# A change to a kernel

A Trainium2 kernel in Tile. Each change is traced through the code before it is run; then its result is given, and at the end why.

## The inputs

From the reference program:

~~~python
D_MODEL = 1024
BATCH = 1
SEQ = 2048
DEPTH = 2
CTX_LEN = 256
GRID_W = 64
HG_HEADS = 4
HG_DK = 64
HG_DV = 64
HG_W = HG_HEADS * HG_DV
MLA_HEADS = 4
MLA_NOPE = 128
MLA_ROPE = 64
MLA_DV = 128
MLA_Q_RANK = 256
MLA_KV_RANK = 128
MLA_QK = MLA_NOPE + MLA_ROPE
MLA_W = MLA_HEADS * MLA_DV
MLA_SCALE = MLA_QK ** -0.5
GLA_HEADS = 4
GLA_DK = 32
GLA_DV = 64
GLA_GATE_RANK = 16
GLA_TAU = 16.0
GLA_W = GLA_HEADS * GLA_DV
MIX_W = HG_W + MLA_W + GLA_W
CHUNK = 64
Q_BLOCK = 128
ROPE_BASE = 10000.0
ROPE_FREQS = MLA_ROPE // 4
NORM_EPS = 1e-6
FORGET_MIN = 1e-6
DEEPNORM_ALPHA = (2 * DEPTH) ** 0.25
DEEPNORM_BETA = (8 * DEPTH) ** -0.25
IN_SPLITS = (HG_HEADS * HG_DK, HG_HEADS * HG_DK, HG_HEADS * HG_DK, HG_W, HG_W,
             MLA_Q_RANK, MLA_KV_RANK, MLA_ROPE, MLA_W,
             GLA_HEADS * GLA_DK, GLA_HEADS * GLA_DK, GLA_W, GLA_GATE_RANK, GLA_GATE_RANK, GLA_W)
IN_W = sum(IN_SPLITS)
kernel_name = "hymba_hgrn2_mla_gla_prefix_trunk"
F32 = jnp.float32
def setup_inputs(seed: int = 0) -> dict:
    key = jax.random.key(seed)
    ks = jax.random.split(key, 19)
    def nrm(k, shape, s):
        return jax.random.normal(k, shape, F32) * s
    D = D_MODEL
    return {
        "x": nrm(ks[0], (BATCH, SEQ, D), 1.0),
        "c": nrm(ks[1], (BATCH, D), 1.0),
        "ctx": nrm(ks[2], (BATCH, CTX_LEN, D), 1.0),
        "c_ctx": nrm(ks[3], (D,), 1.0),
        "w_mod": nrm(ks[4], (DEPTH, D, 3 * D), 0.5 * D ** -0.5),
        "b_mod": nrm(ks[5], (DEPTH, 3 * D), 0.02),
        "w_in": nrm(ks[6], (DEPTH, D, IN_W), D ** -0.5),
        "w_out": nrm(ks[7], (DEPTH, MIX_W, D), DEEPNORM_BETA * MIX_W ** -0.5),
        "ln_g": 1.0 + nrm(ks[8], (DEPTH, D), 0.02),
        "ln_b": nrm(ks[9], (DEPTH, D), 0.02),
        "hg_lb_logits": nrm(ks[10], (DEPTH, 2, HG_HEADS * HG_DK), 0.5),
        "hg_norm_g": 1.0 + nrm(ks[11], (DEPTH, HG_DV), 0.02),
        "mla_q_norm_g": 1.0 + nrm(ks[12], (DEPTH, MLA_Q_RANK), 0.02),
        "mla_kv_norm_g": 1.0 + nrm(ks[13], (DEPTH, MLA_KV_RANK), 0.02),
        "mla_w_uq": nrm(ks[14], (DEPTH, MLA_Q_RANK, MLA_HEADS * MLA_QK), MLA_Q_RANK ** -0.5),
        "mla_w_ukv": nrm(ks[15], (DEPTH, MLA_KV_RANK, MLA_HEADS * (MLA_NOPE + MLA_DV)),
                          MLA_KV_RANK ** -0.5),
        "gla_w_a2": nrm(ks[16], (DEPTH, 2, GLA_GATE_RANK, GLA_HEADS * GLA_DK),
                         GLA_GATE_RANK ** -0.5),
        "gla_b_a": nrm(ks[17], (DEPTH, 2, GLA_HEADS * GLA_DK), 0.1),
        "gla_norm_g": 1.0 + nrm(ks[18], (DEPTH, GLA_DV), 0.02),
    }
def setup_inputs(seed=0):
    import zlib
    import numpy as np
    out = dict(_drawn_inputs(seed))
    spreads = {}
    factors = {'ctx': 8.0,
     'c_ctx': 8.0,
     'b_mod': 8.0,
     'hg_lb_logits': 8.0,
     'hg_norm_g': 8.0,
     'mla_q_norm_g': 8.0,
     'mla_kv_norm_g': 8.0,
     'mla_w_uq': 8.0,
     'mla_w_ukv': 3.131,
     'gla_w_a2': 6.224,
     'gla_b_a': 8.0,
     'gla_norm_g': 8.0}
    for name, (base, spread) in spreads.items():
        noise = np.random.default_rng([zlib.crc32(name.encode()), seed]).standard_normal(out[name].shape)
        drawn = base * np.exp(spread * noise) if base else spread * noise
        out[name] = __import__('jax').numpy.asarray(drawn.astype(out[name].dtype))
    for name, factor in factors.items():
        out[name] = (out[name] * factor).astype(out[name].dtype)
    return out
~~~

## The kernel

This version passes the check below. Parts that the changes do not touch are left out, as marked.

~~~python
from contextlib import ExitStack
import concourse.bass as bass
import concourse.tile as tile
from concourse import mybir
from concourse.masks import make_identity
F32 = mybir.dt.float32
F32R = mybir.dt.float32r
U8 = mybir.dt.uint8
AF = mybir.ActivationFunctionType
ALU = mybir.AluOpType
AX = mybir.AxisListType
PSUM = bass.MemoryType.PSUM
DRAM = bass.MemoryType.DRAM
P = 128
D = 1024
KD = D // P
CTX = 256
NCT = CTX // P
DEPTH = 2
TCOLS = 1024
NCOLS = 2016
ALPHA = float((2 * DEPTH) ** 0.25)
SCALE = float(192.0 ** -0.5)
EPS = 1e-6
FMIN = 1e-6
SEG = 128
def view(ap, offset, dims, parts=None):
    pd = list(ap.ap[0])
    if parts is not None:
        pd[1] = parts
    return bass.AP(ap.tensor, ap.offset + offset, [pd] + [list(d) for d in dims])
class Route:
    def __init__(self, make, *groups):
        self.pools = {}
        for tags in groups:
            pool = make()
            for t in tags.split():
                self.pools[t] = pool
    def tile(self, shape, dtype, tag=None, bufs=1, name=None):
        return self.pools[tag or name].tile(shape, dtype, tag=tag or name, bufs=bufs, name=name)
class Trunk:
    def __init__(self, ctx, tc, io, nlat):
        self.tc = tc
        self.nc = tc.nc
        self.io = io
        self.nlat = nlat
        self.nt = CTX + nlat
        self.ntiles = self.nt // P
        self.cpool = ctx.enter_context(tc.tile_pool(name="cpool", bufs=1))
        self.npool = 0
        self.dpool = ctx.enter_context(tc.tile_pool(name="dpool", bufs=1, space=DRAM))
        self.constants()
    def pool(self, ctx, psum=False):
        self.npool += 1
        kw = dict(space=PSUM) if psum else {}
        return ctx.enter_context(self.tc.tile_pool(name=f"pool{self.npool}", bufs=1, reuse_waits="tile", **kw))
    def split(self, hi, lo, src, hi_eng="act", lo_eng="dve"):
        nc = self.nc
        if hi_eng == "act":
            nc.scalar.copy(hi, src)
        else:
            nc.vector.tensor_copy(hi, src)
        if lo_eng == "pool":
            nc.gpsimd.tensor_tensor(lo, src, hi, op=ALU.subtract)
        else:
            nc.vector.tensor_tensor(lo, src, hi, op=ALU.subtract)
    def rsqrt(self, pool, v, n, name):
        r = pool.tile([P, n], F32, tag=name, name=name)
        self.nc.gpsimd.tensor_tensor(r, v, self.mhalf[:, :n], op=ALU.pow)
        return r
    def constants(self):
        nc, io, c = self.nc, self.io, self.cpool
        self.ident = c.tile([P, P], F32, name="ident")
        make_identity(nc, self.ident)
        self.mhalf = c.tile([P, 8], F32, name="mhalf")
        nc.vector.memset(self.mhalf, -0.5)
        self.mask = c.tile([P, 6, 64], U8, name="mask")
        with self.tc.tile_pool(name="cm", bufs=1) as cm:
            mf = cm.tile([P, 6, 64], F32, name="mf")
            nc.sync.dma_start(out=mf, in_=io["lmask"])
            nc.vector.tensor_copy(self.mask, mf)
    def scratch(self, l):
        d, c, nt = self.dpool, self.cpool, self.nt
        S = {}
        S["scT"] = c.tile([P, KD, 2], F32, name=f"scT{l}")
        S["shT"] = c.tile([P, KD, 2], F32, name=f"shT{l}")
        S["gate"] = d.tile([2, D], F32, name=f"gate{l}")
        S["F"] = d.tile([P, 2, 3, nt], F32, name=f"dF{l}")
        S["K"] = d.tile([P, 2, 2, nt], F32, name=f"dK{l}")
        S["GK"] = d.tile([P, nt], F32, name=f"dGK{l}")
        S["Q"] = d.tile([P, 3, nt], F32, name=f"dQ{l}")
        S["nat"] = d.tile([nt, 1536], F32, name=f"dnat{l}")
        S["cqT"] = d.tile([P, 2, nt], F32, name=f"dcq{l}")
        S["kT"] = d.tile([P, 2, nt], F32, name=f"dkT{l}")
        S["kN"] = d.tile([P, self.ntiles, P], F32, name=f"dkN{l}")
        S["sb"] = d.tile([P, self.ntiles, 2, 3, 64], F32, name=f"dsb{l}")
        S["y"] = d.tile([nt, D], F32, name=f"dy{l}")
        return S
    def silu_columns(self):
        nc, io, c = self.nc, self.io, self.cpool
        cs = c.tile([P, 2, KD], F32, name="cs")
        nc.sync.dma_start(out=cs[:, 0], in_=io["c"][0].rearrange("(k p) -> p k", p=P))
        nc.sync.dma_start(out=cs[:, 1], in_=io["c_ctx"].rearrange("(k p) -> p k", p=P))
        self.sc = c.tile([P, KD, 2], F32, name="sc")
        nc.scalar.activation(self.sc.rearrange("p k i -> p i k"), cs, AF.Sigmoid)
        nc.vector.tensor_mul(self.sc, self.sc, cs.rearrange("p i k -> p k i"))
    def mod_first(self, S, R, ps, first):
        nc, io = self.nc, self.io
        pm = [ps.tile([2, 512], F32, tag="pj", bufs=4, name="pm") for _ in range(4)]
        for k in range(KD):
            w = R.tile([P, 2 * D], F32, tag=("hh", "hl")[k % 2], bufs=4, name="wmod")
# ... lines 112 to 116 left out
        bm = R.tile([P, 24], F32, name="bmc")
        nc.sync.dma_start(out=bm, in_=io["bmod_cols"])
        row = R.tile([2, 2 * D], F32, tag="srow", name="mrow")
        pt = ps.tile([P, 2 * KD, 2], F32, tag="tz", name="pmt")
# ... lines 121 to 129 left out
    def mod_rest(self, S0, S1, R, bm0):
        nc, io = self.nc, self.io
        sr = R.tile([P, 2, D], F32, tag="srow", name="srow")
        nc.sync.dma_start(out=sr[:, 0], in_=io["c"].to_broadcast([P, D]))
        nc.sync.dma_start(out=sr[:, 1], in_=io["c_ctx"].unsqueeze(0).to_broadcast([P, D]))
        for i in range(2):
            for n in range(0, D, 512):
                sg = R.tile([P, 512], F32, tag="wmt", bufs=3, name="sgr")
                nc.scalar.activation(sg, sr[:, i, n:n + 512], AF.Sigmoid)
                nc.vector.tensor_mul(sr[:, i, n:n + 512], sr[:, i, n:n + 512], sg)
        mc = R.tile([P, 32, 2], F32, name="mc")
        b3 = bm0.unsqueeze(2)
        yield
        for j in range(32):
            mp = R.tile([P, 2, 2], F32, tag="mp", bufs=2, name="mp")
            ni = 2 if j < 24 else 1
            for n in range(2):
                cs = slice(n * 512, (n + 1) * 512)
                w = R.tile([P, 512], F32, tag="wmt", bufs=3, name="wmt")
                nc.sync.dma_start(out=w, in_=io["w_modT"][j * P:(j + 1) * P, cs])
                jk = R.tile([P, 512], F32, name="jkm")
# ... lines 151 to 160 left out
        bm = R.tile([P, 24], F32, name="bmd")
# ... lines 162 to 166 left out
        gc = R.tile([P, KD], F32, name="gcol")
# ... lines 168 to 170 left out
    def lower_bounds(self, S):
        nc, c = self.nc, self.cpool
        lg = c.tile([P, DEPTH, 4], F32, name="lg")
        nc.sync.dma_start(out=lg, in_=self.io["lb_cols"])
        mx = c.tile([P, 4], F32, name="lmx")
# ... lines 176 to 183 left out
        lb = c.tile([P, 4], F32, name="lb")
# ... lines 185 to 187 left out
        oml = c.tile([P, 4], F32, name="oml")
        nc.vector.tensor_scalar(oml, lb, -1.0, 1.0, op0=ALU.mult, op1=ALU.add)
        S["lb"], S["oml"] = lb, oml
    def gate_weights(self, l, S, R):
        nc, io, c = self.nc, self.io, self.cpool
        raw = R.tile([96, 2, P], F32, tag="jk", name="wa2r")
        nc.sync.dma_start(out=raw, in_=io["w_a2"][l])
        S["wa2"] = c.tile([96, 2, P], F32R, tag="wa2", name=f"wa2{l}")
        nc.vector.tensor_copy(S["wa2"], raw)
        nc.vector.tensor_tensor(S["wa2"][64:96], raw[64:96], S["wa2"][64:96], op=ALU.subtract)
        S["ba"] = c.tile([P, 2], F32, tag="ba", name=f"ba{l}")
        nc.sync.dma_start(out=S["ba"], in_=io["ba_cols"][l])
    def latent_weights(self, l, S, R, ps):
        nc, io, c = self.nc, self.io, self.cpool
        uq = R.tile([P, 4, 256], F32, tag="xt", bufs=3, name="uq")
        nc.sync.dma_start(out=uq, in_=io["uqT"][l].rearrange("h d r -> d h r"))
        uk = R.tile([P, 4, P], F32, tag="stg", bufs=4, name="uk")
        nc.scalar.dma_start(out=uk, in_=io["ukT"][l].rearrange("h d r -> d h r"))
        ur = R.tile([P, 2, 256], F32, tag="stg", bufs=4, name="ur")
        nc.scalar.dma_start(out=ur, in_=io["uqr"][l].rearrange("(b p) n -> p b n", p=P))
        S["mh"] = c.tile([P, 2, 4, P], F32R, tag="mh", name=f"mh{l}")
        S["ml"] = c.tile([P, 2, 4, P], F32R, tag="ml", name=f"ml{l}")
        for b in range(2):
            pw = ps.tile([P, 4, P], F32, tag="tr", bufs=2, name="pw")
# ... lines 212 to 214 left out
        S["urh"] = c.tile([P, 2, 256], F32R, tag="urh", name=f"urh{l}")
        S["url"] = c.tile([P, 2, 256], F32R, tag="url", name=f"url{l}")
        self.split(S["urh"], S["url"], ur)
        S["uv"] = c.tile([P, 4, P], F32, tag="uv", name=f"uv{l}")
        nc.sync.dma_start(out=S["uv"], in_=io["uv"][l].rearrange("r (h d) -> r h d", h=4))
    def xrows(self, l, t):
        if l > 0:
            return self.xs[t * P:(t + 1) * P, :]
        if t < NCT:
            return self.io["ctx"][0][t * P:(t + 1) * P, :]
        return self.io["x"][0][(t - NCT) * P:(t - NCT + 1) * P, :]
    def project(self, l, S, after):
        nc, io = self.nc, self.io
        with ExitStack() as ctx:
            R = Route(lambda: self.pool(ctx), "hh hl", "stg gcat gq gkv",
# ... lines 230 to 243 left out
            else:
                pad = R.tile([P, 64 * 64], F32, name="pad")
# ... lines 246 to 255 left out
            for nm, n in (("gcat", 512), ("gq", 256), ("gkv", 128)):
                S[nm] = R.tile([P, n], F32, name=nm)
# ... lines 258 to 289 left out
    GROUPS = ([(TCOLS + 1536, 224), (TCOLS + 1760, 256)] + [(256 * g, 256) for g in range(4)]
              + [(TCOLS + 256 * g, 256) for g in range(6)])
    NGROUP = len(GROUPS)
    def group_weights(self, l, R, g, first=False):
        nc = self.nc
        c0, n = self.GROUPS[g]
        wsrc = self.io["w_in"][l].rearrange("(k p) n -> p k n", p=P)
        wh = R.tile([P, KD, 256], F32R, tag="wh", bufs=2, name="wh")
        wl = R.tile([P, KD, 256], F32R, tag="wl", bufs=2, name="wl")
        for kk in range(2):
            w = R.tile([P, 4, 256], F32, tag="wraw", bufs=3, name="wraw")
            ks = slice(4 * kk, 4 * kk + 4)
            nc.sync.dma_start(out=w[:, :, :n], in_=wsrc[:, ks, c0:c0 + n])
            self.split(wh[:, ks, :n], wl[:, ks, :n], w[:, :, :n])
        return wh, wl
    def normed_pair(self, l, S, R, ps, pr, plain=False):
# ... lines 306 to 308 left out
        for j in range(2):
            xt = R.tile([P, D], F32, tag="xt", bufs=3, name="xt")
            nc.sync.dma_start(out=xt, in_=self.xrows(l, 2 * pr + j))
            st = R.tile([P, 2, 6], F32, tag="st", bufs=2, name="st")
            for i in range(2):
                nc.vector.bn_stats(st[:, i, :], xt[:, i * 512:(i + 1) * 512])
            mv = R.tile([P, 2], F32, tag="mv", bufs=2, name="mv")
            nc.vector.bn_aggr(mv, st)
            ve = R.tile([P, 1], F32, tag="ve", bufs=2, name="ve")
# ... lines 318 to 321 left out
        hf = R.tile([P, KD, 256], F32, tag="hf", bufs=2, name="hf")
        for kp in range(KD // 2):
            pt = ps.tile([P, 2, 2, P], F32, tag="tr", bufs=2, name="pt")
# ... lines 325 to 337 left out
    def modulate(self, S, hf, pr):
        who = 1 if 2 * pr < NCT else 0
        for k in range(KD):
            self.nc.scalar.activation(hf[:, k, :], hf[:, k, :], AF.Identity,
                                      bias=S["shT"][:, k, who:who + 1], scale=S["scT"][:, k, who:who + 1])
    def split_pair(self, R, hf):
        hh = R.tile([P, KD, 256], F32R, tag="hh", bufs=4, name="hh")
        hl = R.tile([P, KD, 256], F32R, tag="hl", bufs=4, name="hl")
        for k in range(0, KD, 4):
            ks = slice(k, k + 4)
            self.split(hh[:, ks], hl[:, ks], hf[:, ks], hi_eng="dve")
        return hh, hl
    def group(self, l, S, R, ps, g, w, h, pairs):
# ... lines 351 to 353 left out
        def natural(pr):
            pj = ps.tile([P, 2, 256], F32, tag="pj", bufs=4, name="pj")
            for j in range(2):
                tk = slice(j * P, (j + 1) * P)
                for k in range(KD):
                    for a, b in ((0, 0), (0, 1), (1, 0)):
                        nc.tensor.matmul(pj[:, j, :n], h[pr][a][:, k, tk], w[b][:, k, :n],
                                         start=(k == 0 and a + b == 0), stop=(k == KD - 1 and a == 1))
            return pj
        def transposed(pr):
            pj = ps.tile([P, 2, 256], F32, tag="pj", bufs=4, name="pj")
            for j in range(2):
                cs = slice(j * P, (j + 1) * P)
                for k in range(KD):
                    for a, b in ((0, 0), (1, 0), (0, 1)):
                        nc.tensor.matmul(pj[:, j, :], w[b][:, k, cs], h[pr][a][:, k, :],
                                         start=(k == 0 and a + b == 0), stop=(k == KD - 1 and b == 1))
            return pj
        def stage():
            return R.tile([P, 2, 256], F32, tag="stg", bufs=4, name="stg")
        if g == 0:
            xs = R.tile([P, 2, 3, 256], F32, tag="gxs", name="gxs")
# ... lines 376 to 423 left out
    def rope(self, pool, out, src, t, per_tile):
# ... lines 425 to 427 left out
        tbl = pool.tile([P, 2, 2, 64], F32, tag="ropt", bufs=2, name="ropt")
# ... lines 429 to 431 left out
        def table(c):
            return tbl[:, c, 0:nt, :] if per_tile else tbl[:, c, 0:1, :].to_broadcast([P, n, 64])
        ta = pool.tile([P, 4, 64], F32, tag="ropa", name="ropa")
        tb = pool.tile([P, 4, 64], F32, tag="ropb", name="ropb")
# ... lines 436 to 444 left out
    def rms(self, pool, pj, n, tag):
        nc = self.nc
        jk = pool.tile([P, 256], F32, tag="jk", name="jk")
        ss = pool.tile([P, 2], F32, tag="ss", bufs=2, name="ss")
        for j in range(2):
            nc.scalar.activation(jk[:, :n], pj[:, j, 0:n], AF.Square, accum_out=ss[:, j:j + 1])
        nc.vector.tensor_scalar(ss, ss, 1.0 / n, EPS, op0=ALU.mult, op1=ALU.add)
        return self.rsqrt(pool, ss, 2, tag)
    def key_latents(self, S, pp, ps, pj, pr, xs):
# ... lines 454 to 456 left out
        cn = pp.tile([P, 2, P], F32, tag="ltn", bufs=2, name="ltn")
# ... lines 458 to 460 left out
        kd = pp.tile([P, 2, 2, 64], F32, tag="lkd", bufs=2, name="lkd")
# ... lines 462 to 466 left out
        zh = pp.tile([P, 2, 32], F32R, tag="zh", name="zh")
        zn = pp.tile([P, 2, 96], F32, tag="zn", bufs=2, name="zn")
# ... lines 469 to 472 left out
        pt = ps.tile([P, 4, P], F32, tag="tr", bufs=2, name="ptl")
        pz = ps.tile([96, 2, P], F32, tag="tz", name="pz")
# ... lines 475 to 478 left out
        tt = pp.tile([P, 4, P], F32, tag="ltt", bufs=2, name="ltt")
        nc.scalar.copy(tt, pt)
        zaT = pp.tile([96, 256], F32R, tag="zaT", name="zaT")
        nc.scalar.copy(zaT, pz.rearrange("p j n -> p (j n)"))
        px = ps.tile([P, 2, 256], F32, tag="px", name="px")
# ... lines 484 to 486 left out
        tk = slice(pr * 256, pr * 256 + 256)
        nc.sync.dma_start(out=S["kT"][:, :, tk], in_=tt.rearrange("p (c j) n -> p c (j n)", c=2))
        nc.scalar.dma_start(out=S["kN"][:, t:t + 2, :], in_=cn)
    def query_latents(self, S, pp, ps, pj, pr):
        nc = self.nc
        r = self.rms(pp, pj, 256, "rsq")
        cn = pp.tile([P, 2, 256], F32, tag="lqn", name="lqn")
# ... lines 494 to 496 left out
        pt = ps.tile([P, 2, 2, P], F32, tag="tr", bufs=2, name="ptl")
# ... lines 498 to 500 left out
        tt = pp.tile([P, 2, 256], F32, tag="ltt", bufs=2, name="ltt")
        nc.scalar.copy(tt, pt.rearrange("p b j n -> p b (j n)"))
        nc.scalar.dma_start(out=S["cqT"][:, :, pr * 256:pr * 256 + 256], in_=tt)
    def gla_decay(self, S, pp, xs, pairs):
        nc = self.nc
        n = len(pairs)
        for d in range(2):
            x = xs[:, d, :n, :]
            a = pp.tile([P, 3, 256], F32, tag="gab", name="gab")[:, :n, :]
# ... lines 510 to 516 left out
    def head_rows(self, h):
        e, s = divmod(h, 4)
        if s < 2:
            return slice(s * P + 64 * e, s * P + 64 * e + 64), slice(64 * e, 64 * e + 64), s, h
        r = 64 * e + 32 * (s - 2)
        return slice(2 * P + r, 2 * P + r + 32), slice(r, r + 32), 2, h
    def chunk_products(self, rp, rps, kT, vt, name):
        nc = self.nc
        pk = rps.tile([P, 3, P], F32, tag="mi", name="pk")
        for b in range(3):
            nc.tensor.transpose(pk[:, b, :], kT[:, b, :], self.ident)
        kn = rp.tile([P, 3 * P], F32, tag="kn", bufs=2, name="kn")
        nc.scalar.copy(kn, pk.rearrange("p b n -> p (b n)"))
        pu = rps.tile([P, 2, 512], F32, tag="R", name=name)
        for h in (0, 1, 4, 5, 2, 3, 6, 7):
            ksl, rows, blk, vb = self.head_rows(h)
            for c in range(2):
                cs = slice(64 * c, 64 * c + 64)
                nc.tensor.matmul(pu[rows, c, blk * 64:blk * 64 + 64], kn[cs, ksl],
                                 vt[cs, vb * 64:vb * 64 + 64], start=True, stop=True,
                                 tile_position=(64 * c, rows.start))
        return pu
    def back_states(self, S, rp, rps):
        nc = self.nc
        st = rp.tile([P, 3, 64], F32, tag="sf", bufs=4, name="stb")
        nc.vector.memset(st, 0.0)
        for t in list(range(NCT))[::-1] + list(range(NCT, self.ntiles))[::-1]:
            tk = slice(t * P, (t + 1) * P)
            f = rp.tile([P, 1 + 3 * SEG], F32, tag="fa", bufs=2, name="bf")
            nc.gpsimd.memset(f[:, 0:1], 0.0)
            nc.sync.dma_start(out=f[:, 1:].rearrange("p (b n) -> p b n", b=3), in_=S["F"][:, 1, :, tk])
            k = rp.tile([P, 3, SEG], F32, tag="ka", bufs=2, name="bk")
            nc.scalar.dma_start(out=k[:, 0:2, :], in_=S["K"][:, 1, :, tk])
            nc.scalar.dma_start(out=k[:, 2, :], in_=S["GK"][:, tk])
            vt = rp.tile([P, 512], F32, tag="vg", bufs=2, name="bv")
            nc.sync.dma_start(out=vt, in_=S["nat"][tk, 0:512])
            pe = rp.tile([P, 3 * SEG], F32, tag="qa", name="bpe")
            nc.vector.tensor_tensor_scan(pe, f[:, 0:3 * SEG], self.reset, 0.0, op0=ALU.mult, op1=ALU.max)
            tt = rp.tile([P, 3, SEG // 64], F32, tag="btt", bufs=2, name="btt")
# ... lines 556 to 558 left out
            nc.vector.tensor_tensor(kf, kf, pe, op=ALU.mult)
            pu = self.chunk_products(rp, rps, k, vt, "pub")
            for c in (1, 0):
                nc.scalar.dma_start(out=S["sb"][:, t, c], in_=st)
                nst = rp.tile([P, 3, 64], F32, tag="sf", bufs=4, name="stb")
                for b in range(3):
                    nc.vector.scalar_tensor_tensor(
                        out=nst[:, b, :], in0=st[:, b, :], scalar=tt[:, b, c:c + 1],
                        in1=pu[:, c, b * 64:b * 64 + 64], op0=ALU.mult, op1=ALU.add)
                st = nst
            yield
    def recur(self, l, S, rp, rps):
# ... lines 571 to 573 left out
        st = rp.tile([P, 3, 64], F32, tag="sf", bufs=4, name="stf")
        nc.vector.memset(st, 0.0)
        for t in range(self.ntiles):
            tk = slice(t * P, (t + 1) * P)
            need = l < DEPTH - 1 or t >= NCT
            fa = rp.tile([P, 2, 3, SEG], F32, tag="fa", bufs=2, name="fa")
            nc.sync.dma_start(out=fa, in_=S["F"][:, :, :, tk])
            ka = rp.tile([P, 2, 3, SEG], F32, tag="ka", bufs=2, name="ka")
            for d in range(2):
                nc.scalar.dma_start(out=ka[:, d, 0:2, :], in_=S["K"][:, d, :, tk])
                nc.scalar.dma_start(out=ka[:, d, 2, :], in_=S["GK"][:, tk])
            vt = rp.tile([P, 1024], F32, tag="vg", bufs=2, name="vg")
            nv = 1024 if need else 512
            nc.sync.dma_start(out=vt[:, :nv], in_=S["nat"][tk, 0:nv])
            if need:
                qs = self.qs[t % 2]
                nc.sync.dma_start(out=qs[:, 0:2 * SEG].rearrange("p (b n) -> p b n", b=2), in_=S["Q"][:, 0:2, tk])
                for e in range(2):
                    for i in range(2):
                        r = 64 * e + 32 * i
                        nc.sync.dma_start(out=view(qs[r:r + 32], 2 * SEG + 64 * i, [[SEG, 2], [1, 64]]),
                                          in_=S["Q"][r:r + 32, 2, tk].rearrange("p (c n) -> p c n", c=2))
                sbt = rp.tile([P, 2, 3, 64], F32, tag="sbt", bufs=2, name="sbt")
                nc.scalar.dma_start(out=sbt, in_=S["sb"][:, t])
                qa = rp.tile([P, 2, L4], F32, tag="qa", name="qa")
                for d in range(2):
                    nc.vector.tensor_tensor(qa[:, 1 - d, 0:2 * SEG], qs[:, 0:2 * SEG],
                                            fa[:, d, 0:2, :].rearrange("p b n -> p (b n)"), op=ALU.mult)
                    pat = [[SEG, 2], [64, 2], [1, 64]]
                    nc.vector.tensor_tensor(view(qa[:, 1 - d], 2 * SEG, pat), view(qs[:], 2 * SEG, pat),
                                            view(fa[:, d, 2], 0, [[64, 2], [0, 2], [1, 64]]), op=ALU.mult)
                ksum = rp.tile([P, 3, SEG], F32, tag="km", bufs=2, name="ksum")
                nc.vector.tensor_tensor(ksum, ka[:, 0], ka[:, 1], op=ALU.add)
                acc = rp.tile([P, 2, 256], F32, tag="acc", bufs=2, name="acc")
            ta = fa
            for lv in range(-1, 6):
                c = 1 if lv < 0 else 1 << lv
                if need:
                    if lv < 0:
                        km = ksum
                    else:
                        km = rp.tile([P, 3, SEG], F32, tag="km", bufs=2, name="km")
                        nc.scalar.copy(km.rearrange("p b (a d c) -> p (b a) d c", d=2, c=c),
                                       view(ka[:], 0, [[2 * c, L3 // (2 * c)], [L3 + c, 2], [1, c]]))
                    self.level_scores(rps, km, qs if lv < 0 else qa, c, lv, acc)
                if lv < 0:
                    continue
                nb = L3 // (2 * c)
# ... lines 622 to 648 left out
                tn = rp.tile([P, 2, 3, SEG // (2 * c)], F32, tag=f"t{lv}", name=f"t{lv}")
                nc.vector.tensor_tensor(tn.rearrange("p d b n -> p (d b n)"), view(tap, 0, [[2, 2 * nb]]),
                                        view(tap, 1, [[2, 2 * nb]]), op=ALU.mult)
                ta = tn
            pu = self.chunk_products(rp, rps, ka[:, 0], vt, "puf")
            sts = []
            for c in range(2):
                sts.append(st)
                nst = rp.tile([P, 3, 64], F32, tag="sf", bufs=4, name="stf")
                for b in range(3):
                    nc.vector.scalar_tensor_tensor(
                        out=nst[:, b, :], in0=st[:, b, :], scalar=ta[:, 0, b, c:c + 1],
                        in1=pu[:, c, b * 64:b * 64 + 64], op0=ALU.mult, op1=ALU.add)
                st = nst
            if need:
                self.chunk_outputs(S, rp, rps, t, acc, qa, vt, sbt, sts)
            yield
    def level_scores(self, rps, km, q, c, lv, acc):
        nc = self.nc
        pa = rps.tile([P, 2, 512], F32, tag="R", name="pa")
        for sl in range(3):
            n = 128 if sl == 2 else 64
            for ch in range(2):
                tk = ch * 64
                o = sl * SEG + ch * n
                for e in range(2):
                    rows = slice(64 * e, 64 * e + 64)
                    if lv < 0:
                        mv = q[rows, o:o + n]
                    else:
                        mv = view(q[rows], o, [[2 * c, n // (2 * c)], [4 * SEG + c, 2], [1, c]])
                    nc.tensor.matmul(pa[64 * ch:64 * ch + 64, e, sl * 64:sl * 64 + n],
                                     km[rows, sl, tk:tk + 64], mv, start=True, stop=True,
                                     tile_position=(64 * e, 64 * ch))
        if lv < 0:
            nc.scalar.copy(acc, pa[:, :, 0:256])
        else:
            nc.vector.copy_predicated(
                acc.rearrange("p e (s i) -> p e s i", i=64),
                self.mask[:, lv, :].unsqueeze(1).unsqueeze(1).to_broadcast([P, 2, 4, 64]),
                pa[:, :, 0:256].rearrange("p e (s i) -> p e s i", i=64))
    def chunk_outputs(self, S, rp, rps, t, acc, qa, vt, sbt, sts):
        nc = self.nc
        for c in range(2):
            hs = slice(64 * c, 64 * c + 64)
            nc.scalar.copy(self.abd[hs, :, hs], acc[hs].rearrange("p e (s i) -> p (e s) i", i=64))
        po = rps.tile([P, 2, 512], F32, tag="R", name="po")
        for h in range(8):
            e, sl = divmod(h, 4)
            nc.tensor.matmul(po[:, e, sl * 64:sl * 64 + 64], self.abd[:, h, :], vt[:, h * 64:h * 64 + 64],
                             start=(sl == 0), stop=False, skip_group_check=True)
        for c in range(2):
            hs = slice(64 * c, 64 * c + 64)
            for sl in range(4):
                b = min(sl, 2)
                o = sl * SEG + 64 * c if sl < 2 else 2 * SEG + SEG * c + 64 * (sl - 2)
                for d in range(2):
                    for e in range(2):
                        rows = slice(64 * e, 64 * e + 64)
                        sv = sbt[rows, c, b, :] if d == 0 else sts[c][rows, b, :]
                        nc.tensor.matmul(po[hs, e, sl * 64:sl * 64 + 64], qa[rows, d, o:o + 64], sv,
                                         start=False, stop=(d == 1 and sl == 3), skip_group_check=True,
                                         tile_position=(64 * e, 64 * c))
        o = rp.tile([P, 512], F32, tag="o", bufs=2, name="o")
        nc.scalar.copy(o.rearrange("p (e n) -> p e n", e=2), po[:, :, 0:256])
        sq = rp.tile([P, 512], F32, tag="sq", name="sq")
        nc.vector.tensor_mul(sq, o, o)
        ss = rp.tile([P, 8], F32, tag="rss", bufs=2, name="rss")
        nc.vector.tensor_reduce(ss, sq.rearrange("p (h d) -> p h d", d=64), axis=AX.X, op=ALU.add)
        nc.vector.tensor_scalar(ss, ss, 1.0 / 64, EPS, op0=ALU.mult, op1=ALU.add)
        r = self.rsqrt(rp, ss, 8, "rrs")
        o3 = o.rearrange("p (h d) -> p h d", d=64)
        nc.vector.tensor_tensor(o3, o3, r.unsqueeze(2).to_broadcast([P, 8, 64]), op=ALU.mult)
        nc.vector.tensor_mul(o, o, vt[:, 512:1024])
        nc.sync.dma_start(out=S["y"][t * P:(t + 1) * P, 0:512], in_=o)
    def query_group(self, S, ap, aps, t):
        nc = self.nc
        G = {}
        cq = ap.tile([P, 2, 256], F32, tag="cq", bufs=2, name="cq")
        nc.sync.dma_start(out=cq, in_=S["cqT"][:, :, t * P:t * P + 256])
        ch = ap.tile([P, 2, 256], F32R, tag="cqh", name="cqh")
        cl = ap.tile([P, 2, 256], F32R, tag="cql", name="cql")
        self.split(ch, cl, cq)
        G["qh"], G["ql"] = [], []
        for hp in range(2):
            qh = ap.tile([P, 2, 256], F32R, tag="qh", bufs=4, name="qh")
            ql = ap.tile([P, 2, 256], F32R, tag="ql", bufs=4, name="ql")
            pq = aps.tile([P, 2, 256], F32, tag="mi", name="pq")
# ... lines 737 to 747 left out
        for j in range(2):
            pr = aps.tile([P, 256], F32, tag="mi", name="pr")
# ... lines 750 to 755 left out
            qn = ap.tile([P, 4, 2, 64], F32, tag="qn", name="qn")
# ... lines 757 to 762 left out
            pt = aps.tile([P, 4, P], F32, tag="mi", name="ptq")
            for h in range(4):
                nc.tensor.transpose(pt[:, h, :], qn[:, h].rearrange("p i f -> p (i f)"), self.ident)
            rh = ap.tile([P, 4, P], F32R, tag="rh", bufs=3, name="rh")
            rl = ap.tile([P, 4, P], F32R, tag="rl", bufs=3, name="rl")
# ... lines 768 to 771 left out
    def attend(self, S, K, ap, aps, G, t, j):
# ... lines 773 to 775 left out
        tk = slice(j * P, (j + 1) * P)
        mg = ap.tile([P, 512], F32, tag="mg", bufs=2, name="mg")
        nc.sync.dma_start(out=mg, in_=S["nat"][t * P:(t + 1) * P, 1024:1536])
        ym = ap.tile([P, 512], F32, tag="ym", bufs=2, name="ym")
        for hp in range(2):
            pexp, rinv = [], []
            for i in range(2):
                h = 2 * hp + i
                sx = ap.tile([P, self.nt], F32, tag="sx", bufs=3, name="sx")
                mx = ap.tile([P, 8], F32, tag="mx", bufs=2, name="mx")
                nb = 0
                for s in range(0, nk, 512):
                    n = min(512, nk - s)
                    pss = aps.tile([P, 512], F32, tag="s", bufs=2, name="pss")
# ... lines 790 to 798 left out
                nm = ap.tile([P, 1], F32, tag="nm", bufs=2, name="nm")
# ... lines 800 to 804 left out
                sm = ap.tile([P, 1], F32, tag="sm", bufs=4, name="sm")
                nc.scalar.activation(sx[:, :nk], sx[:, :nk], AF.Exp, bias=nm, accum_out=sm)
                ri = ap.tile([P, 1], F32, tag="ri", bufs=4, name="ri")
# ... lines 808 to 810 left out
            oc = aps.tile([P, 256], F32, tag="oc", name="oc")
            def weigh(kc, ph, pl):
                for c in range(2):
                    ks = slice((kc + c) * P, (kc + c + 1) * P)
                    nc.tensor.matmul(oc, K["cnh"][:, ks], ph[:, c, :], start=(kc + c == 0), stop=False)
                    nc.tensor.matmul(oc, K["cnl"][:, ks], ph[:, c, :], start=False, stop=False)
                for c in range(2):
                    ks = slice((kc + c) * P, (kc + c + 1) * P)
                    nc.tensor.matmul(oc, K["cnh"][:, ks], pl[:, c, :], start=False, stop=(kc + c == nch - 1))
            held = None
            for kc in range(0, nch, 2):
                pt = aps.tile([P, 2, 2, P], F32, tag="pt", bufs=2, name="ptp")
# ... lines 823 to 825 left out
                ph = ap.tile([P, 2, 256], F32R, tag="ph", bufs=2, name="ph")
                pl = ap.tile([P, 2, 256], F32R, tag="pl", bufs=2, name="pl")
# ... lines 828 to 832 left out
            os_ = ap.tile([P, 256], F32, tag="os", bufs=2, name="os")
            nc.scalar.copy(os_, oc)
            po = aps.tile([P, 2, P], F32, tag="mi", name="poa")
# ... lines 836 to 844 left out
    def mix(self, l, S):
        nc = self.nc
        with ExitStack() as ctx:
# ... lines 848 to 851 left out
            with self.tc.high_priority(offset=self.AHEAD):
                K = {nm: ap.tile([P, self.nt], F32R, name=nm) for nm in ("cth", "ctl", "ks", "cnh", "cnl")}
# ... lines 854 to 857 left out
                for i in range(3):
                    if i == 2:
                        G = self.query_group(S, ap, ps, order[0])
                    for s in range(0, self.nt, 512):
                        n = min(512, self.nt - s)
                        ks = slice(s, s + n)
                        w = ap.tile([P, 512], F32, tag="cq", bufs=2, name="kraw")[:, :n]
                        (nc.scalar if i % 2 else nc.sync).dma_start(out=w, in_=src[i][:, ks])
                        if i == 1:
                            nc.scalar.copy(K["ks"][:, ks], w)
                            nc.vector.tensor_tensor(K["ks"][64:128, ks], w[64:128, :], K["ks"][64:128, ks],
                                                    op=ALU.subtract)
# ... lines 870 to 872 left out
            self.reset = rp.tile([P, 3 * SEG], F32, name="reset")
            nc.gpsimd.memset(self.reset, 0.0)
            nc.gpsimd.memset(view(self.reset[:], 0, [[64, 3 * SEG // 64]]), 1.0)
            self.qs = [rp.tile([P, 4 * SEG], F32, name=f"qs{i}") for i in range(2)]
            for q in self.qs:
                nc.gpsimd.memset(q[:, 2 * SEG:4 * SEG], 0.0)
            self.abd = rp.tile([P, 8, P], F32, name="abd")
            nc.gpsimd.memset(self.abd, 0.0)
            def attention(G):
                for i, t in enumerate(order):
                    nxt = None
                    for j in range(2):
                        if j == 1 and i + 1 < len(order):
                            nxt = self.query_group(S, ap, ps, order[i + 1])
                        yield from self.attend(S, K, ap, ps, G, t + j, j)
                    G = nxt
            def recurrence():
                yield from self.back_states(S, rp, ps)
                yield from self.recur(l, S, rp, ps)
# ... lines 892 to 907 left out
    def output(self, l, S):
        nc, io = self.nc, self.io
        last = l == DEPTH - 1
        with ExitStack() as ctx:
            R = Route(lambda: self.pool(ctx), "yt", "woa", "sto mvo veo rso", "gate", "lng lnb", "z", "xto", "wob", "yhl")
            ps = Route(lambda: self.pool(ctx, psum=True), "low", "pz", "tr")
            nc.vector.memset(ps.tile([P, 512], F32, name="low")[:, 0:1], 0.0)
            wh, wl = [], []
            src = io["w_out"][l].rearrange("(k p) n -> p k n", p=P)
            for k in range(KD):
                w = R.tile([P, D], F32, tag="yt", bufs=2, name="woraw")
                nc.sync.dma_start(out=w, in_=src[:, k, :])
                tag, n = ("woa", 12) if k < 6 else ("wob", 4)
                wh.append(R.tile([P, D], F32R, tag=tag, bufs=n, name="woh"))
                wl.append(R.tile([P, D], F32R, tag=tag, bufs=n, name="wol"))
                self.split(wh[k], wl[k], w, lo_eng="dve" if k % 2 else "pool")
            gates = {}
            def gate(who):
                if who not in gates:
                    gates[who] = R.tile([P, D], F32, tag="gate", name="gate")
                    nc.sync.dma_start(out=gates[who], in_=S["gate"][who:who + 1, :].to_broadcast([P, D]))
                return gates[who]
            gate(0 if last else 1)
            lng = R.tile([P, D], F32, name="lng")
            lnb = R.tile([P, D], F32, name="lnb")
            nc.scalar.dma_start(out=lng, in_=io["ln_g"][l:l + 1, :].to_broadcast([P, D]))
            nc.scalar.dma_start(out=lnb, in_=io["ln_b"][l:l + 1, :].to_broadcast([P, D]))
            def turned(t):
                yt = R.tile([P, D], F32, tag="yt", bufs=2, name="yt")
                nc.sync.dma_start(out=yt, in_=S["y"][t * P:(t + 1) * P, :])
                yhl = R.tile([P, 2, KD, P], F32R, tag="yhl", bufs=2, name="yhl")
                yh, yl = yhl[:, 0], yhl[:, 1]
                for q in range(2):
                    pt = ps.tile([P, 4, P], F32, tag="tr", bufs=2, name="pty")
                    for i in range(4):
                        k = 4 * q + i
                        nc.tensor.transpose(pt[:, i, :], yt[:, k * P:(k + 1) * P], self.ident)
                    self.split(yh[:, 4 * q:4 * q + 4, :], yl[:, 4 * q:4 * q + 4, :], pt)
                return yh, yl
            tiles = list(range(NCT if last else 0, self.ntiles))
            nxt = turned(tiles[0])
            for t in tiles:
# ... lines 950 to 954 left out
                xt = R.tile([P, D], F32, tag="xto", bufs=2, name="xto")
                nc.scalar.dma_start(out=xt, in_=self.xrows(l, t))
                z = R.tile([P, D], F32, tag="z", bufs=2, name="z")
                for n in range(2):
                    cs = slice(n * 512, (n + 1) * 512)
                    pz = ps.tile([P, 512], F32, tag="pz", bufs=2, name="pzo")
# ... lines 961 to 966 left out
                st = R.tile([P, 2, 6], F32, tag="sto", bufs=2, name="sto")
                for i in range(2):
                    nc.vector.bn_stats(st[:, i, :], z[:, i * 512:(i + 1) * 512])
                mv = R.tile([P, 2], F32, tag="mvo", bufs=2, name="mvo")
                nc.vector.bn_aggr(mv, st)
                ve = R.tile([P, 1], F32, tag="veo", bufs=2, name="veo")
# ... lines 973 to 981 left out
    AHEAD = 600
    LEAD = 2
    WHEN = 2
    CHEAP = 0.2
    PACE = 2.5
    EARLY = 1000
    def run(self):
        self.xs = None
        S = [self.scratch(l) for l in range(DEPTH)]
        self.silu_columns()
        for l in range(DEPTH):
            self.project(l, S[l], S[1] if l == 0 else None)
            self.mix(l, S[l])
            if l < DEPTH - 1:
                self.xs_next = self.dpool.tile([self.nt, D], F32, name=f"xs{l}")
            self.output(l, S[l])
            if l < DEPTH - 1:
                self.xs = self.xs_next
def host_arrays(i):
# ... lines 1001 to 1007 left out
    def heads(a, b):
        r = []
        for e in range(2):
            for s in range(4):
                h, src = (2 * s + e, a) if s < 2 else (2 * e + s - 2, b)
                r.append(src[64 * h:64 * h + 64])
        return np.concatenate(r)
# ... lines 1015 to 1025 left out
    pos_c = np.tile(np.arange(64, dtype=f), nlat // 64)
    inv = f(1.0) / (f(10000.0) ** (np.arange(16, dtype=f) / f(16)))
    ang = (np.stack([pos_r, pos_c], -1)[:, :, None] * inv).astype(np.float64)
    cs, sn = np.cos(ang).astype(f), np.sin(ang).astype(f)
    j = np.arange(64)
    masks = []
    for lv in range(6):
        c = 1 << lv
        same = (j[:, None] // (2 * c)) == (j[None, :] // (2 * c))
        masks.append(same & ((j[:, None] // c) != (j[None, :] // c)))
    mask = np.stack(masks, 1).astype(np.float32)
# ... lines 1037 to 1055 left out
def build(nc, arrays, nlat):
    io = {}
    for name, a in arrays.items():
        io[name] = nc.dram_tensor(f"in_{name}_dram", a.shape, mybir.dt.from_np(a.dtype), kind="ExternalInput").ap()
    io["out"] = nc.dram_tensor("out_0_dram", (1, nlat, D), F32, kind="ExternalOutput").ap()
    with tile.TileContext(nc, schedule_with_timeline_sim=True) as tc, ExitStack() as ctx:
        Trunk(ctx, tc, io, nlat).run()
def kernel(**inputs):
    import concourse.bacc as bacc
    from concourse.bass_utils import run_bass_kernel_spmd
    arrays, nlat = host_arrays(inputs)
    nc = bacc.Bacc("TRN2", target_bir_lowering=False, num_devices=1)
    build(nc, arrays, nlat)
    r = run_bass_kernel_spmd(nc, [{f"in_{k}_dram": v for k, v in arrays.items()}], core_ids=[0])
    return r.results[0]["out_0_dram"]
~~~

## The check

Each version is built for the chip and then run in the instruction-level simulator with its race detector on. The run must end, and the outputs must be finite and agree with the reference within bounds. A version can fail by a data race, a semaphore race, a deadlock, NaN or inf, wrong values, a read of memory that it has not written, or a refusal by the build. The simulator fills memory that was never written with NaN and refuses most reads of bytes that still belong to an earlier tile. Tile gives a tile its slot at its first write; tiles of one tag take their slots in the order in which the code first writes them, while other ready work may be reordered; a deadlock over slots is found when the kernel is built.

## Change 1, to the kernel above

~~~diff
--- before.py
+++ after.py
@@ -527,12 +527,12 @@
             nc.tensor.transpose(pk[:, b, :], kT[:, b, :], self.ident)
         kn = rp.tile([P, 3 * P], F32, tag="kn", bufs=2, name="kn")
         nc.scalar.copy(kn, pk.rearrange("p b n -> p (b n)"))
-        pu = rps.tile([P, 2, 512], F32, tag="R", name=name)
+        pu = [rps.tile([P, 192], F32, tag="R", bufs=2, name=name) for _ in range(2)]
         for h in (0, 1, 4, 5, 2, 3, 6, 7):
             ksl, rows, blk, vb = self.head_rows(h)
             for c in range(2):
                 cs = slice(64 * c, 64 * c + 64)
-                nc.tensor.matmul(pu[rows, c, blk * 64:blk * 64 + 64], kn[cs, ksl],
+                nc.tensor.matmul(pu[c][rows, blk * 64:blk * 64 + 64], kn[cs, ksl],
                                  vt[cs, vb * 64:vb * 64 + 64], start=True, stop=True,
                                  tile_position=(64 * c, rows.start))
         return pu
@@ -564,7 +564,7 @@
                 for b in range(3):
                     nc.vector.scalar_tensor_tensor(
                         out=nst[:, b, :], in0=st[:, b, :], scalar=tt[:, b, c:c + 1],
-                        in1=pu[:, c, b * 64:b * 64 + 64], op0=ALU.mult, op1=ALU.add)
+                        in1=pu[c][:, b * 64:b * 64 + 64], op0=ALU.mult, op1=ALU.add)
                 st = nst
             yield
     def recur(self, l, S, rp, rps):
@@ -604,7 +604,11 @@
                                             view(fa[:, d, 2], 0, [[64, 2], [0, 2], [1, 64]]), op=ALU.mult)
                 ksum = rp.tile([P, 3, SEG], F32, tag="km", bufs=2, name="ksum")
                 nc.vector.tensor_tensor(ksum, ka[:, 0], ka[:, 1], op=ALU.add)
-                acc = rp.tile([P, 2, 256], F32, tag="acc", bufs=2, name="acc")
+                acc = rp.tile([P, 512], F32, tag="acc", bufs=2, name="acc")
+                v2 = rp.tile([P, 2, 256], F32, tag="v2", bufs=2, name="v2")
+                for e in range(2):
+                    nc.sync.dma_start(out=v2[64 * e:64 * e + 64],
+                                      in_=S["nat"][tk, 256 * e:256 * e + 256].rearrange("(c j) n -> j c n", c=2))
             ta = fa
             for lv in range(-1, 6):
                 c = 1 if lv < 0 else 1 << lv
@@ -658,45 +662,45 @@
                 for b in range(3):
                     nc.vector.scalar_tensor_tensor(
                         out=nst[:, b, :], in0=st[:, b, :], scalar=ta[:, 0, b, c:c + 1],
-                        in1=pu[:, c, b * 64:b * 64 + 64], op0=ALU.mult, op1=ALU.add)
+                        in1=pu[c][:, b * 64:b * 64 + 64], op0=ALU.mult, op1=ALU.add)
                 st = nst
             if need:
-                self.chunk_outputs(S, rp, rps, t, acc, qa, vt, sbt, sts)
+                self.chunk_outputs(S, rp, rps, t, acc, qa, v2, vt, sbt, sts)
             yield
     def level_scores(self, rps, km, q, c, lv, acc):
         nc = self.nc
-        pa = rps.tile([P, 2, 512], F32, tag="R", name="pa")
+        pa = rps.tile([P, 512], F32, tag="R", bufs=2, name="pa")
         for sl in range(3):
             n = 128 if sl == 2 else 64
             for ch in range(2):
                 tk = ch * 64
                 o = sl * SEG + ch * n
+                po = ch * 256 + sl * 64
                 for e in range(2):
                     rows = slice(64 * e, 64 * e + 64)
                     if lv < 0:
                         mv = q[rows, o:o + n]
                     else:
                         mv = view(q[rows], o, [[2 * c, n // (2 * c)], [4 * SEG + c, 2], [1, c]])
-                    nc.tensor.matmul(pa[64 * ch:64 * ch + 64, e, sl * 64:sl * 64 + n],
-                                     km[rows, sl, tk:tk + 64], mv, start=True, stop=True,
-                                     tile_position=(64 * e, 64 * ch))
+                    nc.tensor.matmul(pa[rows, po:po + n], km[rows, sl, tk:tk + 64], mv, start=True, stop=True,
+                                     tile_position=(64 * e, 64 * e))
         if lv < 0:
-            nc.scalar.copy(acc, pa[:, :, 0:256])
+            nc.scalar.copy(acc, pa)
         else:
-            nc.vector.copy_predicated(
-                acc.rearrange("p e (s i) -> p e s i", i=64),
-                self.mask[:, lv, :].unsqueeze(1).unsqueeze(1).to_broadcast([P, 2, 4, 64]),
-                pa[:, :, 0:256].rearrange("p e (s i) -> p e s i", i=64))
-    def chunk_outputs(self, S, rp, rps, t, acc, qa, vt, sbt, sts):
-        nc = self.nc
+            nc.vector.copy_predicated(acc.rearrange("p (s i) -> p s i", i=64),
+                                      self.mask[:, lv, :].unsqueeze(1).to_broadcast([P, 8, 64]),
+                                      pa.rearrange("p (s i) -> p s i", i=64))
+    def chunk_outputs(self, S, rp, rps, t, acc, qa, v2, vt, sbt, sts):
+        nc = self.nc
+        po = [rps.tile([P, 256], F32, tag="R", bufs=2, name="po") for _ in range(2)]
         for c in range(2):
-            hs = slice(64 * c, 64 * c + 64)
-            nc.scalar.copy(self.abd[hs, :, hs], acc[hs].rearrange("p e (s i) -> p (e s) i", i=64))
-        po = rps.tile([P, 2, 512], F32, tag="R", name="po")
-        for h in range(8):
-            e, sl = divmod(h, 4)
-            nc.tensor.matmul(po[:, e, sl * 64:sl * 64 + 64], self.abd[:, h, :], vt[:, h * 64:h * 64 + 64],
-                             start=(sl == 0), stop=False, skip_group_check=True)
+            for sl in range(4):
+                for e in range(2):
+                    rows = slice(64 * e, 64 * e + 64)
+                    nc.tensor.matmul(po[e][64 * c:64 * c + 64, sl * 64:sl * 64 + 64],
+                                     acc[rows, c * 256 + sl * 64:c * 256 + sl * 64 + 64],
+                                     v2[rows, c, sl * 64:sl * 64 + 64], start=(sl == 0), stop=False,
+                                     skip_group_check=True, tile_position=(64 * e, 64 * c))
         for c in range(2):
             hs = slice(64 * c, 64 * c + 64)
             for sl in range(4):
@@ -706,11 +710,12 @@
                     for e in range(2):
                         rows = slice(64 * e, 64 * e + 64)
                         sv = sbt[rows, c, b, :] if d == 0 else sts[c][rows, b, :]
-                        nc.tensor.matmul(po[hs, e, sl * 64:sl * 64 + 64], qa[rows, d, o:o + 64], sv,
+                        nc.tensor.matmul(po[e][hs, sl * 64:sl * 64 + 64], qa[rows, d, o:o + 64], sv,
                                          start=False, stop=(d == 1 and sl == 3), skip_group_check=True,
                                          tile_position=(64 * e, 64 * c))
         o = rp.tile([P, 512], F32, tag="o", bufs=2, name="o")
-        nc.scalar.copy(o.rearrange("p (e n) -> p e n", e=2), po[:, :, 0:256])
+        for e in range(2):
+            nc.scalar.copy(o[:, e * 256:e * 256 + 256], po[e])
         sq = rp.tile([P, 512], F32, tag="sq", name="sq")
         nc.vector.tensor_mul(sq, o, o)
         ss = rp.tile([P, 8], F32, tag="rss", bufs=2, name="rss")
@@ -876,8 +881,6 @@
             self.qs = [rp.tile([P, 4 * SEG], F32, name=f"qs{i}") for i in range(2)]
             for q in self.qs:
                 nc.gpsimd.memset(q[:, 2 * SEG:4 * SEG], 0.0)
-            self.abd = rp.tile([P, 8, P], F32, name="abd")
-            nc.gpsimd.memset(self.abd, 0.0)
             def attention(G):
                 for i, t in enumerate(order):
                     nxt = None
~~~

### Trace

1. The hunks, in order.
- `chunk_products`: `pu` changes from one `[P, 2, 512]` tile to a list of two `[P, 192]` tiles, tag `R`, `bufs=2`. Matmuls write `pu[c][rows, ...]`.
- `back_states` and the `recur` tail: `in1` becomes `pu[c][:, b*64:...]`.
- `recur`: `acc` becomes `[P, 512]`; a new `v2` `[P, 2, 256]`, tag `v2`, `bufs=2`, is filled by two sync DMAs from `S["nat"]`.
- `level_scores`: `pa` is `[P, 512]`, tag `R`, `bufs=2`; rows are now head half `e`, columns are chunk, slot and query; tile position is `(64e, 64e)`.
- `chunk_outputs`: `abd` is gone; `po` is a list of two `[P, 256]` tiles; 64x64 matmuls take `acc` and `v2`.
- `mix`: `abd` and its memset are removed.

2. PSUM space. Old `R`: 2*512*4 = 4096 bytes, two banks, one buffer. New `R`: the largest tile is 512*4 = 2048 bytes, one bank, two buffers. The total is two banks either way, so no growth. All tags `R` printed for `rps` pass `bufs=2`.

3. SBUF space. `abd` was 8*128*4 = 4096 bytes per partition. `v2` is 2*(2*256*4) = 4096. `acc` stays at 2048 a buffer. Net zero. `v2` is a new tag. Whether `rp` is a plain pool or a `Route` with a tag list is set in left-out lines of `mix`; `self.pools[tag or name]` would matter only for a `Route`. Nothing printed decides it.

4. `pu` indices. For h=0, `head_rows` gives rows 0:64, blk 0; h=4 gives rows 64:128, blk 0; h=2 gives rows 0:32, blk 2; h=7 gives e=1, s=3, rows 96:128, blk 2. Over the eight heads every one of 128 rows by 192 columns is written in each `pu[c]`. The readers take b = 0, 1, 2, columns 0:192. Row tile 64c goes only to tile `pu[c]`, so two row tiles never share a bank here.

5. Could the slots deadlock? In `back_states` both `pu` tiles are first written at h=0 (c=0, then c=1), and the order of readers, c=1 then c=0, needs nothing later of tag `R`. In `recur` the seven `pa` tiles (lv -1 to 5) alternate over two slots; each is released by its copy into `acc`. Then `pu[0]`, `pu[1]` wait for the last two `pa` readers, and `po[0]`, `po[1]` for the `nst` operations of c=0 and c=1. Those need `ta` and `st`, neither of which depends on `po`. `po` is released by the two copies into `o`, and the next tile's `pa` follows. At most two tiles of the tag are ever needed live together, so no cycle appears.

6. `pa` coverage. For ch=0: sl=0 writes columns 0:64, sl=1 64:128, sl=2 128:256. For ch=1: 256:320, 320:384, 384:512. With e=0 on rows 0:64 and e=1 on rows 64:128, all 128x512 values are written, 512 columns being exactly one bank. Every matmul has `start=True` and disjoint columns or quadrants, so cleared bits harm nothing. `nc.scalar.copy(acc, pa)` at lv=-1 then fills `acc` completely, with no unwritten byte.

7. Is one bank written by two row tiles in `pa` a bank conflict? Row tile 0 writes partitions 0:64 and row tile 64 writes 64:128 of the same bank, and the pairs (e=0, e=1) are adjacent with no wait. Before, `e` selected the bank. The Trainium skill's PSUM page quotes a vendor statement that different row tiles cannot access one bank at the same time, but also states that each bank in each partition is a separate RAM, and that the measured collision between row tiles was in one bank x quadrant. Here the quadrants are {0,1} against {2,3}, disjoint, and so are the bytes. The measured quadrant form closes it; a check that goes by bank alone would flag it, so this remains the open risk.

8. Values of `acc`. The lhsT is `km[rows, sl, tk:tk+64]`, so output partition 64e+j is key j of chunk ch, and the columns are the queries. The old layout had partition 64ch+j. The mask is indexed `[:, lv, :]` by partition; it was used for both partition halves with head half and slot broadcast, and depends on j and i within 64 in `host_arrays`. The packing to 128 partitions is in left-out lines, but the old code needed both halves to hold the same pattern, one per chunk. `[P, 8, 64]` matches `s = 8` groups of 64 in 512. Closed.

9. `v2`. For e=1 the source is `nat[tk, 256:512]`, shape [128, 256], rearranged `(c j) n -> j c n` with c=2 to [64, 2, 256]; the destination `v2[64:128]` has that shape. Row 64+j, index c, column sl*64+d holds token 64c+j of head 4+sl, the same value as `vt[64c+j, h*64+d]` with h=4e+sl. Both DMAs write all 128 partitions before the reads, ordered by Tile as accesses of one tile. The need condition is the same for writer and reader.

10. The first matmuls of `chunk_outputs`. With c=1, sl=3, e=1: lhsT `acc[64:128, 448:512]` (K=64 keys, M=64 queries), rhs `v2[64:128, 1, 192:256]`, output `po[1][64:128, 192:256]`, tile position (64, 64). Both operands are F32 and start at the same partition; the output start matches the column tile. This is the sum over keys that the diagonal block of `abd` gave; the old zero blocks contributed nothing.

11. Does the later `start` for c=1 wipe c=0? `start=(sl == 0)` fires once per (c, e). `po[e]` is its own bank, and c=0 covers quadrants 0 and 1, c=1 quadrants 2 and 3. By the PSUM page a first matmul clears bits only over its bank x written quadrants, so c=0's set bits survive. For sl=1..3 the bits are clear and the first write overwrites; the `qa` matmuls then add. Each `po[e]` receives only row tile 64e, so step 7's question does not arise.

12. Order of these matmuls. Step 11 needs sl=0 to precede sl=1 in one bank. Tile keeps TensorE accesses of one PSUM tile in queue order, and the PSUM page says matmuls start and complete in program order. That holds.

13. Remaining reads. `o[:, e*256:e*256+256]` takes `po[e]`, 256 columns, all written: head h=4e+sl lands at column h*64, as before. The gate `vt[:, 512:1024]` is still loaded. No printed line reads `self.abd` any more. ScalarE and VectorE read PSUM one operand at a time; `copy_predicated` has its mask in SBUF.

14. Weighing. Space is unchanged, slot order is acyclic, indices and written bits agree. The riskiest access is `pa[rows, po:po+n]` from two row tiles in one bank; `tile_position=(64 * e, 64 * e)` with rows 64e keeps them in different quadrants. The unseen definition of `rp` is a lesser risk. The forecast is a pass.

Verdict before the run: it passes the check (chance of passing: 70 in 100).

### Result

The version passed the check.

## Why change 1 passed

A near version failed with a data race:

~~~text
PsumBankConflict: PSUM bank conflict (core 0): PE WRITE(po_11464) and the earlier PE WRITE(po_11464) both use PSUM bank 2, partitions 0-31, and nothing orders them: the earlier instruction is PE instruction #7380 and engine PE is only synchronized with PE instructions through #7364. PSUM collision: two Tensor Engine matmuls from different row tiles (stationary operands at SBUF partitions 0 and 64, tiling mode 64x64) write the same PSUM bank quadrant (partitions 0-63 and 0-63) without ordering. The PE array runs different row tiles of one tiling mode concurrently; on trn2 this is NRT error 1004 (PSUM_COLLISION) at 4 or more fp32 columns per matmul and silently wrong sums at 1-2 columns.
[cut]
~~~

From that version to this one (the hunks that bear on the fault; 2 others are left out):

~~~diff
--- before.py
+++ after.py
@@ -605,5 +605,9 @@
                 ksum = rp.tile([P, 3, SEG], F32, tag="km", bufs=2, name="ksum")
                 nc.vector.tensor_tensor(ksum, ka[:, 0], ka[:, 1], op=ALU.add)
-                acc = rp.tile([P, 2, 256], F32, tag="acc", bufs=2, name="acc")
+                acc = rp.tile([P, 512], F32, tag="acc", bufs=2, name="acc")
+                v2 = rp.tile([P, 2, 256], F32, tag="v2", bufs=2, name="v2")
+                for e in range(2):
+                    nc.sync.dma_start(out=v2[64 * e:64 * e + 64],
+                                      in_=S["nat"][tk, 256 * e:256 * e + 256].rearrange("(c j) n -> j c n", c=2))
             ta = fa
             for lv in range(-1, 6):
@@ -659,12 +663,12 @@
                     nc.vector.scalar_tensor_tensor(
                         out=nst[:, b, :], in0=st[:, b, :], scalar=ta[:, 0, b, c:c + 1],
-                        in1=pu[:, c, b * 64:b * 64 + 64], op0=ALU.mult, op1=ALU.add)
+                        in1=pu[c][:, b * 64:b * 64 + 64], op0=ALU.mult, op1=ALU.add)
                 st = nst
             if need:
-                self.chunk_outputs(S, rp, rps, t, acc, qa, vt, sbt, sts)
+                self.chunk_outputs(S, rp, rps, t, acc, qa, v2, vt, sbt, sts)
             yield
     def level_scores(self, rps, km, q, c, lv, acc):
         nc = self.nc
-        pa = rps.tile([P, 2, 512], F32, tag="R", name="pa")
+        pa = rps.tile([P, 512], F32, tag="R", bufs=2, name="pa")
         for sl in range(3):
             n = 128 if sl == 2 else 64
@@ -672,4 +676,5 @@
                 tk = ch * 64
                 o = sl * SEG + ch * n
+                po = ch * 256 + sl * 64
                 for e in range(2):
                     rows = slice(64 * e, 64 * e + 64)
@@ -678,24 +683,23 @@
                     else:
                         mv = view(q[rows], o, [[2 * c, n // (2 * c)], [4 * SEG + c, 2], [1, c]])
-                    nc.tensor.matmul(pa[64 * ch:64 * ch + 64, e, sl * 64:sl * 64 + n],
-                                     km[rows, sl, tk:tk + 64], mv, start=True, stop=True,
-                                     tile_position=(64 * e, 64 * ch))
+                    nc.tensor.matmul(pa[rows, po:po + n], km[rows, sl, tk:tk + 64], mv, start=True, stop=True,
+                                     tile_position=(64 * e, 64 * e))
         if lv < 0:
-            nc.scalar.copy(acc, pa[:, :, 0:256])
+            nc.scalar.copy(acc, pa)
         else:
-            nc.vector.copy_predicated(
-                acc.rearrange("p e (s i) -> p e s i", i=64),
-                self.mask[:, lv, :].unsqueeze(1).unsqueeze(1).to_broadcast([P, 2, 4, 64]),
-                pa[:, :, 0:256].rearrange("p e (s i) -> p e s i", i=64))
-    def chunk_outputs(self, S, rp, rps, t, acc, qa, vt, sbt, sts):
-        nc = self.nc
-        po = rps.tile([P, 2, 512], F32, tag="R", name="po")
+            nc.vector.copy_predicated(acc.rearrange("p (s i) -> p s i", i=64),
+                                      self.mask[:, lv, :].unsqueeze(1).to_broadcast([P, 8, 64]),
+                                      pa.rearrange("p (s i) -> p s i", i=64))
+    def chunk_outputs(self, S, rp, rps, t, acc, qa, v2, vt, sbt, sts):
+        nc = self.nc
+        po = [rps.tile([P, 256], F32, tag="R", bufs=2, name="po") for _ in range(2)]
         for c in range(2):
-            hs = slice(64 * c, 64 * c + 64)
-            for h in range(8):
-                e, sl = divmod(h, 4)
-                nc.tensor.matmul(po[hs, e, sl * 64:sl * 64 + 64], acc[hs, e, sl * 64:sl * 64 + 64],
-                                 vt[hs, h * 64:h * 64 + 64], start=(sl == 0), stop=False, skip_group_check=True,
-                                 tile_position=(64 * c, 64 * c))
+            for sl in range(4):
+                for e in range(2):
+                    rows = slice(64 * e, 64 * e + 64)
+                    nc.tensor.matmul(po[e][64 * c:64 * c + 64, sl * 64:sl * 64 + 64],
+                                     acc[rows, c * 256 + sl * 64:c * 256 + sl * 64 + 64],
+                                     v2[rows, c, sl * 64:sl * 64 + 64], start=(sl == 0), stop=False,
+                                     skip_group_check=True, tile_position=(64 * e, 64 * c))
         for c in range(2):
             hs = slice(64 * c, 64 * c + 64)
@@ -707,9 +711,10 @@
                         rows = slice(64 * e, 64 * e + 64)
                         sv = sbt[rows, c, b, :] if d == 0 else sts[c][rows, b, :]
-                        nc.tensor.matmul(po[hs, e, sl * 64:sl * 64 + 64], qa[rows, d, o:o + 64], sv,
+                        nc.tensor.matmul(po[e][hs, sl * 64:sl * 64 + 64], qa[rows, d, o:o + 64], sv,
                                          start=False, stop=(d == 1 and sl == 3), skip_group_check=True,
                                          tile_position=(64 * e, 64 * c))
         o = rp.tile([P, 512], F32, tag="o", bufs=2, name="o")
-        nc.scalar.copy(o.rearrange("p (e n) -> p e n", e=2), po[:, :, 0:256])
+        for e in range(2):
+            nc.scalar.copy(o[:, e * 256:e * 256 + 256], po[e])
         sq = rp.tile([P, 512], F32, tag="sq", name="sq")
         nc.vector.tensor_mul(sq, o, o)
~~~

The weakest place is the output accumulator, where two sets of matmuls add into the same bytes. In the near version `po` was one tile with bank chosen by `e`. Its score-times-value matmuls used `tile_position=(64 * c, 64 * c)`, while the `qa` matmuls used `(64 * e, 64 * c)`. For c=0, e=1 the first set comes from row tile 0 and the second from row tile 64, both into partitions 0-63 of one bank. The message reports exactly that: stationary operands at partitions 0 and 64, mode 64x64, both on 0-63, unordered. It names no source lines; only this kind of pair fits, and the particular slots are not pinned. By the code, c=1, e=0 is the mirror case.

In the passing version `tile_position=(64 * e, 64 * c)` stands in both sets, so each `po[e]` receives one row tile only. To allow it, `pa[rows, ...]` puts the scores on partitions 64e and `v2` puts the values there. `pa` takes two row tiles in one bank, but at `(64 * e, 64 * e)`, in disjoint quadrants.

The message and the skill's PSUM measurement both state the rule by bank and quadrant. The older `abd` product used all 128 rows, not a 64-row tile.

The trace in hindsight. Step 11 decided it: "Each `po[e]` receives only row tile 64e". Step 12's queue order is enough because of that; across row tiles it would not be. Step 14 calls `pa` the riskiest access, yet the near run broke at `po`, which step 11 had closed.

The pass settles step 7's doubt about the checker: it accepts two row tiles in one bank on disjoint quadrants. For the chip, the skill's measured row-tile collision is within one bank x quadrant, and its clean runs on different quadrants pair two different engines, while its vendor quotation on row tiles speaks of the whole bank; no chip run is shown. Step 3's doubt about `rp` and step 8's reading of the mask packing rested on left-out lines; the pass settles both for this kernel.

To carry over. When a full-array matmul is cut into 64x64 tiles that accumulate with others in PSUM, list the row tile of every matmul writing each bank and quadrant. Two different row tiles of one tiling mode there need an ordering that queue order does not give.
